# A change to a kernel

A Trainium2 kernel in raw Bass. Each change is traced through the code before it is run; then its result is given, and at the end why.

## The inputs

From the reference program:

~~~python
D_MODEL = 1024
BATCH = 1
SEQ = 512
DEPTH = 1
DN_HEADS = 4
DN_HEAD_DIM = 128
DN_WIDTH = DN_HEADS * DN_HEAD_DIM
DN_CONV = 5
DN_CHUNK = 64
N_DIR = 2
SWA_Q_HEADS = 8
SWA_KV_HEADS = 2
SWA_HEAD_DIM = 64
SWA_WIDTH = SWA_Q_HEADS * SWA_HEAD_DIM
SWA_KV_WIDTH = SWA_KV_HEADS * SWA_HEAD_DIM
WINDOW = 128
BLOCK = 128
ROPE_THETA = 10000.0
EPS = 1e-6
MIX_WIDTH = DN_WIDTH + SWA_WIDTH
SPLITS = (DN_WIDTH, DN_WIDTH, DN_WIDTH, DN_WIDTH, N_DIR * DN_HEADS, N_DIR * DN_HEADS,
          SWA_WIDTH, SWA_KV_WIDTH, SWA_KV_WIDTH, SWA_WIDTH)
IN_WIDTH = 4 * DN_WIDTH + 2 * N_DIR * DN_HEADS + 2 * SWA_WIDTH + 2 * SWA_KV_WIDTH
MIX_WIDTH_2 = D_MODEL
ATT_WIDTH = MIX_WIDTH_2 // 2
GMLP_WIDTH = MIX_WIDTH_2 - ATT_WIDTH
ATT_HEAD_DIM = 64
N_ATT_HEADS = ATT_WIDTH // ATT_HEAD_DIM
N_GMLP_GROUPS = 8
GMLP_GROUP_DIM = GMLP_WIDTH // N_GMLP_GROUPS
CHUNK = 128
Q_BLOCK = 128
D_FF = 2816
CONV_WIDTH = 3
Q_END = ATT_WIDTH
K_END = 2 * ATT_WIDTH
V_END = 3 * ATT_WIDTH
def setup_inputs(seed=0):
    out = dict(first_inputs(seed))
    for name, value in second_inputs(seed + 1).items():
        if name != "x":
            out[name + "_2"] = value
    return out
def setup_inputs(seed=0):
    import zlib
    import numpy as np
    out = dict(_drawn_inputs(seed))
    spreads = {}
    factors = {'norm_w': 3.627,
     'dn_out_norm_w': 5.81,
     'swa_q_norm_w': 8.0,
     'swa_k_norm_w': 8.0,
     'swa_sinks': 8.0,
     'norm_mix_g_2': 3.922,
     'gmlp_norm_g_2': 31.745,
     'norm_ffn_g_2': 13.064,
     'conv_b_2': 27.709,
     'norm_final_g_2': 21.596,
     'b_spatial_2': 4.2,
     'b_forget_2': 3.957}
    for name, (base, spread) in spreads.items():
        noise = np.random.default_rng([zlib.crc32(name.encode()), seed]).standard_normal(out[name].shape)
        drawn = base * np.exp(spread * noise) if base else spread * noise
        out[name] = __import__('jax').numpy.asarray(drawn.astype(out[name].dtype))
    for name, factor in factors.items():
        out[name] = (out[name] * factor).astype(out[name].dtype)
    return out
~~~

## The kernel

This version passes the check below. Parts that the changes do not touch are left out, as marked.

~~~python
import math
import numpy as np
import concourse.bass as bass
from concourse import mybir
F32 = mybir.dt.float32
F32R = mybir.dt.float32r
BF16 = mybir.dt.bfloat16
ALU = mybir.AluOpType
ACT = mybir.ActivationFunctionType
AX = mybir.AxisListType
KB = 1024
BASE = 16512
# ... lines 13 to 65 left out
def const_tile():
# ... lines 67 to 75 left out
    put("ones", 1.0)
# ... lines 77 to 106 left out
    def then_inc(self, sem, n):
        return self
# ... lines 109 to 112 left out
class Mark:
# ... lines 114 to 116 left out
    def up(self, key):
        self.n += 1
        assert self.value.setdefault(key, self.n) == self.n, (self.sem.name, key)
        return self.sem
    def at(self, key):
        return self.sem, self.value.get(key, 1)
# ... lines 123 to 125 left out
    def wait_ge(self, sem, value):
        if self.seen.get(sem.name, 0) < value:
            self.seen[sem.name] = value
            self.e.wait_ge(sem, value)
class Ring:
    def __init__(self, emptied, held, at):
        self.emptied, self.held, self.at = emptied, held, at
    def over(self, ids):
        self.ids, self.i = list(ids), 0
    def take(self, key, by, hold=False):
# ... lines 136 to 139 left out
        assert key not in self.at, key
        self.at[key] = (b, self.emptied[b])
# ... lines 142 to 146 left out
def program(nc, x, xt, wflat, cfd, ppd, prd, wsd, tbd, seld, out):
    psum = [nc.alloc_psum_tensor(f"bank{i}", [128, 512], F32) for i in range(8)]
    def sb(name, shape, dt, kb):
        return nc.alloc_sbuf_tensor_at(name, shape, dt, offset=BASE + int(round(kb * KB)))
    NS = 4
    RAW = [sb(f"raw{i}", [128, 1024], F32, 4 * i) for i in range(NS)]
    WH = [sb(f"wh{i}", [128, 1024], F32R, 16 + 4 * i) for i in range(NS)]
    WL = [sb(f"wl{i}", [128, 1024], F32R, 32 + 4 * i) for i in range(NS)]
    C0 = 48
    CT = sb("consts", [128, NCF], F32, C0)
    PT_ = sb("pparams", [128, NPP], F32, C0 + 12)
    RT = sb("rparams", [128, NPR], F32, C0 + 13.125)
    GAIN = sb("gain", [128, 1024], F32, C0 + 16.25)
    NUb = sb("nub", [128, 128], BF16, C0 + 20.25)
    IDb = sb("idb", [128, 128], BF16, C0 + 20.75)
    M3 = sb("m3", [128, 384], F32, C0 + 21)
    CE = sb("ceps", [128, 2], F32, C0 + 22.5)
    small_at = [C0 + 22.625]
    def small(name, cols, shape=None):
        t = sb(name, shape or [128, cols], F32, small_at[0])
        small_at[0] += ((cols * 4 + 31) // 32 * 32) / KB
        assert small_at[0] <= C0 + 28
        return t
    Z0 = C0 + 28
    def zb(name, shape, dt, kb):
        n = 1
        for s in shape[1:]:
            n *= s
        assert kb + n * (2 if dt == BF16 else 4) / KB <= 131.8, name
        return sb(name, shape, dt, Z0 + kb)
    def cf(name, i=0):
        a, w = CF[name]
        return CT[:, a + 128 * i:a + 128 * (i + 1)] if name == "LM" else CT[:, a:a + w]
# ... lines 180 to 189 left out
    XT = zb("xt", [128, 8, 512], F32, 48)
    RB = zb("rb", [128, 512], F32, 116)
    XS1 = zb("xs1", [128, 4, 1024], F32, 88)
    QK = zb("qk", [128, 8, 512], F32, 48)
    VC = zb("vc", [128, 4, 512], F32, 64)
# ... lines 195 to 200 stand in the diff
    R1 = zb("r1", [128, 512], F32, 122)
    R2 = zb("r2", [128, 512], F32, 124)
    SQQ = zb("sqq", [128, 4, 512], F32, 72)
    SQK = zb("sqk", [128, 4, 128], F32, 80)
    TURN = {what: zb("turn" + what, [128, 2, 4, 64], F32, at) for what, at in (("q", 118), ("k", 120))}
    QHL = [sb(f"qhl{h}", [128, 512], F32R, 2 * h) for h in range(8)]
# ... lines 207 to 209 left out
    SS = [small(f"ss{i}", 4) for i in range(3)]
# ... lines 211 to 214 left out
    BETA, NBETA, NGC, GG, SPA, SPB, GC, GL, EG, EGL, EL, NBEG = (g4(n) for n in (
# ... lines 216 to 219 left out
    SSK = small("ssk", 8, [128, 4, 2])
# ... lines 221 to 231 left out
    def work(i, *at):
        at = dict(zip(("XZ", "DD", "MR", "DT"), at))
# ... lines 234 to 250 left out
    WORK = [work(0, *four_at(zb, 32)), work(1, *four_at(sb, 16)), work(2, *four_at(sb, 32)),
            work(3, (zb, (112, 124)), two_at(zb, 108), two_at(sb, C0 + 16.25), two_at(zb, 104))]
# ... lines 253 to 257 left out
    SCAN = [dict(VB=zb("vb0", [128, 512], F32, 68), KD=zb("kd0", [128, 512], F32, 36),
                 VN=zb("vn0", [128, 512], F32, 40), S=zb("s0", [128, 512], F32, 112)),
            dict(VB=zb("vb1", [128, 512], F32, 70), KD=zb("kd1", [128, 512], F32, 46),
                 VN=zb("vn1", [128, 512], F32, 66), S=zb("s1", [128, 512], F32, 124))]
    WS = sb("ws", [128, 8, 128], F32, C0 + 3)
    TB = sb("tb", [128, 896], F32, C0 + 7)
    SEL = sb("sel", [96, 8, 128], BF16, C0 + 7)
    C3 = sb("c3", [96, 512], BF16, C0 + 10.5)
# ... lines 266 to 302 left out
    def mark(name):
        marks.append(Mark(nc, name))
        return marks[-1]
    const_set = mark("const_set")
    w_hi, w_lo, dense = mark("w_hi"), mark("w_lo"), mark("dense")
# ... lines 308 to 314 stand in the diff
    proj = mark("proj")
    inv_p, inv_a, inv_v, inv_g = mark("inv_p"), mark("inv_a"), mark("inv_v"), mark("inv_g")
    scan_p, scan_a, scan_v, scan_g = mark("scan_p"), mark("scan_a"), mark("scan_v"), mark("scan_g")
    swa_p, swa_a, swa_v, swa_g = mark("swa_p"), mark("swa_a"), mark("swa_v"), mark("swa_g")
    dn_a, dn_v, dn_g = mark("dn_a"), mark("dn_v"), mark("dn_g")
    resid = mark("resid")
    fg_p, fg_a, fg_v = mark("fg_p"), mark("fg_a"), mark("fg_v")
    fa_p, fa_a, fa_v, fa_g, fa_l = mark("fa_p"), mark("fa_a"), mark("fa_v"), mark("fa_g"), mark("fa_l")
    qk_hi, qk_lo, v_lo = mark("qk_hi"), mark("qk_lo"), mark("v_lo")
    gm_p, gm_a, gm_v, gm_g = mark("gm_p"), mark("gm_a"), mark("gm_v"), mark("gm_g")
    ffn_a, ffn_v, act_hi, act_lo = mark("ffn_a"), mark("ffn_v"), mark("act_hi"), mark("act_lo")
    fin_a, fin_v, fin_g = mark("fin_a"), mark("fin_v"), mark("fin_g")
# ... lines 327 to 350 left out
    G, BI = Ring(emptied, held, BANK), Ring(emptied, held, BANK)
    do = lambda *a: ORDER.append(a)
    issued = [NS, 0]
    last_split = [27]
    def w_ahead(u):
        u = min(u, last_split[0], NU - 1)
        while issued[1] <= u:
# ... lines 358 to 360 left out
            do("prep", issued[1])
# ... lines 362 to 365 left out
    def split(which, tb, half):
        G.take((which, tb, half), (x_lo, (which, tb, half)))
        do("split", which, tb, half)
# ... lines 369 to 384 left out
    G.over(range(8))
    do("begin")
    issued[1] = 1
    for k in range(8):
        if k < 2:
            do("prep_half", k)
        do("x_split", k)
        if k % 2:
            w_ahead(k // 2)
    for tb in range(4):
        do("stat", 0, tb)
        do("scale", 0, tb)
    do("masks")
    for u0, by in ((U_Q, lambda tb: (proj, ("q", tb))), (U_KV, lambda tb: (proj, ("v", tb)))):
        for tb in range(4):
            G.take(("tok", u0, tb), by(tb))
        for i in range(4):
# ... lines 402 to 406 left out
            if u0 == U_KV:
                do("rope_sq", i)
# ... lines 409 to 411 left out
        if u0 == U_Q:
            do("rope_tables")
            G.take("rb", (norm_a, "rb"))
            do("rms_row")
    def qk_norm():
        for j in range(8):
            G.take(("qsum", j), (qk_a, ("ln", j)))
            do("qsum", j)
            yield
        for j in range(8):
            do("qexp", j)
# ... lines 423 to 429 left out
    def gates():
# ... lines 431 to 433 left out
        do("gate2")
        yield
    def rope_turn(ids):
        for i in ids:
            G.take(("rope", i), (rope_v, ("lo", i, 1)))
            do("rope_t", i)
            yield
    def invert(cb):
# ... lines 442 to 449 left out
        do("inv_m", cb)
# ... lines 451 to 456 left out
        do("inv_mt", cb)
# ... lines 458 to 463 left out
        for lvl in range(1, 7):
            take(("x", lvl), (inv_v, ("x", cb, lvl)))
            do("inv_x", cb, lvl)
            if lvl == 2:
                do("inv_tri", cb)
            if lvl == 4:
                do("inv_causal", cb)
# ... lines 471 to 473 left out
            do("inv_d", cb, lvl)
# ... lines 475 to 477 left out
        do("inv_x7", cb)
# ... lines 479 to 483 left out
    def swa():
        pieces = 32
        for n in range(pieces + 2):
# ... lines 487 to 497 left out
            if 0 <= n - 2 < pieces:
                do("swa_o", n - 2)
# ... lines 500 to 503 left out
    for j in range(12):
# ... lines 505 to 509 left out
        if j < 9:
            do("conv_rms", j)
            do("conv_copy", j)
        if j:
            do("conv", j - 1)
            do("silu", j - 1)
        if j == 0:
            do("gate_dt")
        if j == 2:
            do("gate_beta")
        if j >= 9:
            do("conv_rms", j)
# ... lines 522 to 526 left out
        if 2 <= j <= 9:
            do("square", j - 2)
        if j in (1, 4):
            step(g2)
    do("conv", 11)
    do("silu", 11)
    G.over((0, 1, 2, 3))
    g1 = in_turn(qk_norm(), *(g for i in range(4) for g in (rope_turn((i,)), to_tokens("v", (i,)))), rope_turn((4,)), to_tokens("k"))
    PREP = {(0, 2): U_SZ + 2, (1, 1): U_SZ + 3, (1, 3): U_Z, (2, 2): U_Z + 1, (3, 0): U_Z + 2, (4, 0): U_Z + 3}
    def tok_pieces(u0, name):
        ids, i = G.ids, G.i
        G.over((0, 1, 2, 3))
        for tb in range(4):
            G.take(("tok", u0, tb), (proj, (name, tb)))
        G.ids, G.i = ids, i
        for n in range(16):
            k, tb = n // 4, n % 4
            do("tok_b", u0, k, "n0", SLOT0, 512, tb)
            if (u0 - U_SZ + k, tb) in PREP:
                w_ahead(PREP[u0 - U_SZ + k, tb])
            if k == 3 and u0 == U_SZ:
                do("tok_end", u0, tb)
# ... lines 549 to 556 stand in the diff
    BI.over((4,))
    gi = [invert(cb) for cb in range(4)]
    gs = swa()
    decays = [(cb, d) for cb in EARLY + LATE for d in range(2)]
    for n in tok_pieces(U_Z, "z"):
# ... lines 562 to 567 left out
        if 7 <= n < 15:
            do("inv_mb", *decays[n - 7])
        if n in (12, 14):
            step(gi[EARLY[n // 2 - 6]])
        if n == 13:
            BANK[("swa", 5)] = (5, emptied[5])
            G.over((6, 7))
            step(gs)
    assert not step(g1)
    for b in (4, 6, 7):
        BANK[("swa", b)] = (b, emptied[b])
    BI.over((0, 1, 2, 3))
# ... lines 580 to 593 left out
    for g in gi:
        assert not step(g)
# ... lines 596 to 600 left out
    BI.over(range(8))
    G = BI
    def take_at(b, key, by):
        BI.over((b,))
# ... lines 605 to 656 left out
    do("z_gain")
# ... lines 658 to 664 left out
    BI.over((2, 4))
    split("m1", 0, 1)
    split("m1", 1, 1)
    scan_qs(1, 3)
    scan_vn(1, 3)
    BI.over((0, 2))
    split("m1", 2, 1)
    split("m1", 3, 1)
# ... lines 673 to 679 left out
    BI.over((2, 4, 0, 1))
# ... lines 681 to 910 left out
    for tb in range(4):
        do("down_last", tb)
        do("finish", tb)
    do("end")
    def x_at(X, which, tb, half):
        slot = slot_of[which]
        a, d_ = slot[half * 4], slot[half * 4 + 2]
        ts = slice(tb * 128, (tb + 1) * 128)
        if slot[half * 4 + 3] == a + 3:
            return X[:, a:a + 4, ts]
        return X[:].rearrange("p (a b) n -> p a b n", b=2)[:, a // 2:d_ // 2 + 1:(d_ - a) // 2, :, ts]
# ... lines 922 to 934 left out
    def sync_engine(e):
        on = On(e)
# ... lines 937 to 949 left out
        def begin():
# ... lines 951 to 972 left out
        def b2_load():
# ... lines 974 to 977 left out
            on.wait_ge(*rope_v.at("ko"))
# ... lines 979 to 995 left out
        def finish(tb):
# ... lines 997 to 1001 left out
        return dict(begin=begin, load=load, x_again=x_again, b2_load=b2_load, twice=twice, gain=gain, finish=finish, end=end)
    def pool_engine(e):
        on = On(e)
        def prep(u):
            n = widths[u]
            on.wait_ge(*w_hi.at(u))
            if u == U_F:
                lo = slice(32, 40)
                wh, raw = (t_[:].rearrange("p (k c) -> p k c", c=128)[:, :, lo] for t_ in (WH[u % NS], RAW[u % NS]))
                e.tensor_tensor(wh, raw, wh.bitcast(F32), ALU.subtract).then_inc(w_lo.up(u), 1)
                return
            e.tensor_tensor(WL[u % NS][:, 0:n], RAW[u % NS][:, 0:n], WH[u % NS][:, 0:n].bitcast(F32), ALU.subtract).then_inc(w_lo.up(u), 1)
        def prep_half(k):
            on.wait_ge(*w_hi.at(0 if k else "first"))
# ... lines 1016 to 1021 stand in the diff
            on.wait_ge(*inv_v.at(("mb0", cb, d)))
            e.tensor_tensor(h3(mb), h3(mb), bc4((cf("SL"), cf("SU"))[d]), ALU.mult).then_inc(inv_g.up(("mb1", cb, d)), 1)
            if d:
                on.wait_ge(*inv_g.at(("mb1", cb, 1)))
                both = W["MB"][0][:]
                e.tensor_tensor(both, both, mb, ALU.add).then_inc(inv_g.up(("mb", cb)), 1)
        def inv_first(cb):
            W = WORK[cb]
            on.wait_ge(*inv_g.at(("m", cb)))
            for d in range(2):
                e.tensor_tensor(h3(W["DD"][:, lower(d)]), h3(raw(cb)), bc4(cf("LM", d)), ALU.mult).then_inc(
                    inv_g.up(("dd", cb, 0, d)), 1)
        def inv_d(cb, lvl):
# ... lines 1035 to 1040 left out
        def inv_tri(cb):
# ... lines 1042 to 1045 left out
            for d in (1, 0):
                e.tensor_tensor(h3(MP[cb][:, d, :]), h3(raw(cb)), bc4(cf(("triL", "triU")[d])), ALU.mult).then_inc(
                    inv_g.up(("mp", cb, d)), 1)
        def inv_x7(cb):
            W = WORK[cb]
            on.wait_ge(*const_set.at("half"))
            for d in range(2):
# ... lines 1053 to 1055 left out
                e.tensor_tensor(h3(W["NH"][d][:]), h3(W["DT"][:, upper(d)].bitcast(F32)), bc4(HALF[:]), ALU.subtract).then_inc(
                    inv_g.up(("nh", cb, d)), 1)
        def inv_causal(cb):
            for d in range(2):
                at = h3(AT[cb][:, d, :])
                on.wait_ge(*inv_v.at(("a0", cb, d)))
                e.tensor_tensor(at, at, bc4(cf(("triU", "triL")[d])), ALU.mult).then_inc(inv_g.up(("a", cb, d)), 1)
        def inv_m(cb):
            r = h3(raw(cb))
            on.wait_ge(*inv_v.at(("m0", cb)))
            e.tensor_tensor(r, r, bc4(cf("ident")), ALU.add).then_inc(inv_g.up(("m", cb)), 1)
        def z_gain():
# ... lines 1068 to 1072 left out
        def swa_o(n):
# ... lines 1074 to 1101 left out
        def fa_low(j):
            on.wait_ge(*x_hi.at(("m2", j)))
            e.tensor_tensor(XL[:, j, :], ATT[:, j, :], XH[:, j, :].bitcast(F32), ALU.subtract).then_inc(fa_l.up(j), 1)
        def gm_w():
            on.wait_ge(s_b2, 48)
            for half in range(2):
                w4 = WS[:, 4 * half:4 * half + 4, :]
                e.tensor_tensor(w4, w4, bc4(cf("triU")), ALU.mult).then_inc(gm_g.up(("w", half)), 1)
        def gm_sq(n):
            on.wait_ge(*proj.at(("vg", n)))
            on.wait_ge(*fg_v.at("lo"))
            if n > 1:
                on.wait_ge(*gm_v.at(("ss", n - 2)))
            e.tensor_tensor(VSQ[n % 2][:], VG[:, n, :], VG[:, n, :], ALU.mult).then_inc(gm_g.up(("sq", n)), 1)
        def gm_gain(tb):
            on.wait_ge(*gm_v.at(("ss", 3)))
            on.wait_ge(s_params, 32)
            e.tensor_tensor(VG[:, tb, :], VG[:, tb, :], pr("gmlp_norm_g_2"), ALU.mult).then_inc(gm_g.up(("gain", tb)), 1)
        def finish(tb):
            if tb == 3:
# ... lines 1122 to 1128 stand in the diff
        def act(out_, in_, f, up, **k):
            return e.activation(out_, in_, f, **k).then_inc(up, 1)
        def begin():
            e.dma_start(RAW[0][:, 0:512], unit0[:, 0:512]).then_inc(s_w_first, 16)
            e.dma_start(PT_[:, 0:8], ppd[:, 0:8]).then_inc(s_gain, 16)
            e.dma_start(CT[:, 0:128], cfd[:, 0:128]).then_inc(s_ident, 16)
            on.wait_ge(*const_set.at("eps"))
            act(CE[:, 1:2], eps, ACT.Sqrt, norm_a.up("table"))
        def prep_half(k):
            on.wait_ge(*(s_w[0] if k else s_w_first, 16))
            act(WH[0][:, k * 512:(k + 1) * 512], RAW[0][:, k * 512:(k + 1) * 512], ACT.Copy, w_hi.up(0 if k else "first"))
        def x_split(k):
            on.wait_ge(s_gain, 16)
            on.wait_ge(s_xt[k], 16)
            act(XH[:, k, :], XT[:, k, :], ACT.Copy, x_hi.up(("n0", k)), scale=pp("norm_w", k))
# ... lines 1144 to 1147 left out
        def prep(u):
# ... lines 1149 to 1156 left out
        def stat(i, tb):
# ... lines 1158 to 1162 left out
            act(XS[:, tb, :], H[:, tb, :], ACT.Square, norm_a.up(("ss", i, tb)), accum_out=SS[i][:, tb:tb + 1])
            on.wait_ge(*norm_a.at(("ss", i, tb)))
            act(RS[i][:, tb:tb + 1], SS[i][:, tb:tb + 1], ACT.Sqrt, norm_a.up(("rms", i, tb)), bias=eps, scale=1.0 / D)
        def split(which, tb, half):
# ... lines 1167 to 1175 left out
        def conv_copy(j):
            b, _ = BANK[("ch", U_CH + j)]
            dst = QK[:, j, :] if j < 8 else VC[:, j - 8, :]
            on.wait_ge(*conv_v.at((j, 0)))
            on.wait_ge(s_params, 32)
            act(dst, psum[b][:, :], ACT.Copy, conv_a.up(j), scale=pp("dn_conv_w", j * 5 + 2))
        def silu(j):
            dst = QK[:, j, :] if j < 8 else VC[:, j - 8, :]
            on.wait_ge(*conv_v.at((j, 4)))
            act(dst, dst, ACT.Silu, conv_s.up(j))
# ... lines 1186 to 1192 stand in the diff
            act(SL8[j][:], psum[b][:, :], ACT.Ln, qk_a.up(("ln", j)), bias=eps)
        def qexp(j):
            on.wait_ge(*qk_a.at(("ln", j)))
            on.wait_ge(*const_set.at("lnq"))
            act(SL8[j][:], SL8[j][:], ACT.Exp, qk_a.up(("exp", j)), scale=-0.5, bias=LNQ[:] if j < 4 else 0.0)
        def to_tok(what, cb):
            b, _ = BANK[(what, cb)]
            on.wait_ge(*tok_p.at((what, cb)))
            on.wait_ge(*qk_v.at(7))
            act((VT if what == "v" else KT)[:, cb, :], psum[b][:, :], ACT.Copy, tok_a.up((what, cb)))
        def gate1():
# ... lines 1204 to 1208 left out
            for d in range(2):
                act(BETA[:, d], bl[:, d], ACT.Exp, gate_a.up(("beta", d)), scale=-1.0)
            on.wait_ge(*gate_v.at("abs"))
            act(SPB[:], SPB[:], ACT.Exp, gate_a.up("exp"), scale=-1.0)
            on.wait_ge(*gate_a.at("exp"))
            act(SPB[:], SPB[:], ACT.Ln, gate_a.up("ln"), bias=1.0)
        def gate2():
# ... lines 1216 to 1220 left out
        def rope_sq(tb):
            on.wait_ge(*proj.at(("q", tb)))
            act(SQQ[:, tb, :], SWR[:, tb, 128:640], ACT.Square, rope_a.up(("sq", tb)))
        def rope_root(tb):
            on.wait_ge(*rope_v.at(("ss", tb)))
            act(SSQ[:, tb, :], SSQ[:, tb, :], ACT.Sqrt, rope_a.up(("root", tb)), bias=eps, scale=1.0 / 64)
        def rope_keys():
            on.wait_ge(*proj.at(("k", 3)))
            act(SQK[:], SWR[:, :, 0:128], ACT.Square, rope_a.up("sqk"))
            on.wait_ge(*rope_v.at("ssk"))
            act(SSK[:], SSK[:], ACT.Sqrt, rope_a.up("rootk"), bias=eps, scale=1.0 / 64)
# ... lines 1232 to 1247 left out
        def tok_end(u0, tb):
# ... lines 1249 to 1251 left out
            r = dict(scale=RS[0][:, tb:tb + 1])
# ... lines 1253 to 1273 left out
        def inv_decay(cb, d):
# ... lines 1275 to 1278 left out
            act(ee, ee, ACT.Exp, inv_a.up(("ee", cb, d)), scale=-1.0)
# ... lines 1280 to 1291 left out
        def inv_d(cb, lvl):
# ... lines 1293 to 1297 left out
        def swa_e(n):
# ... lines 1299 to 1301 left out
            act(PM[n % 2][:, 0:nk], PM[n % 2][:, 0:nk], ACT.Exp, swa_a.up(("p", n)), bias=MX[:, qb, h:h + 1], scale=-1.0,
# ... lines 1303 to 1312 left out
        def kd_first(d):
# ... lines 1314 to 1317 left out
            for h in range(4):
                act(hs(SCAN[d]["KD"], h), hs(KT[:, cb, :], h), ACT.Copy, scan_a.up(("kd", d) if h == 3 else ("kd", d, h)),
                    scale=EGL[:, d, cb, h:h + 1])
# ... lines 1321 to 1333 left out
        def scan_oq(d, r):
            if o_first(d, r):
# ... lines 1336 to 1338 left out
                for h in range(4):
                    act(hs(O[:, cb, :], h), hs(psum[b], h), ACT.Copy, scan_a.up(("oq", d, r) if h == 3 else ("oq", d, r, h)),
                        scale=EG[:, d, cb, h:h + 1])
        def dn_sq(cb):
# ... lines 1343 to 1346 left out
            on.wait_ge(*dn_a.at(("sq", cb, 3)))
# ... lines 1348 to 1360 left out
        def gelu(u0, tb):
# ... lines 1362 to 1364 left out
            if u0 == U_U2:
                on.wait_ge(*gm_v.at(("ss", 3)))
            act(X[:, tb, :], psum[b][:, :], ACT.Gelu_apprx_tanh, proj.up((name, tb)))
        def qk2(j, what):
# ... lines 1369 to 1374 left out
            for i, half in ((0, slice(0, 64)), (1, slice(64, 128))):
                act(X[j % 2][half, i, :], psum[b][half, :], ACT.Copy, qk_hi.up((name, j, i)), scale=1.0 if what else 0.125)
# ... lines 1377 to 1401 left out
        def gm_root():
            on.wait_ge(*gm_v.at(("ss", 3)))
            act(VSS[:], VSS[:], ACT.Sqrt, gm_a.up("root"), bias=eps, scale=1.0 / 64)
        def up_post(j):
            for half, T_, c in ((0, TA, j), (1, TGG, 22 + j)):
# ... lines 1407 to 1413 left out
                act(T_[j % 2][:], psum[b][:, :], ACT.Identity, ffn_a.up((j, half)), scale=pp("conv_w_2", 88 + c), bias=pp("conv_b_2", c))
# ... lines 1415 to 1423 left out
        def finish(tb):
            for n in range(2):
                on.wait_ge(*fin_v.at(("h", tb, n)))
                on.wait_ge(*dense.at((U_DOWN - 1, 0)))
                act(OUT[:, tb, n * 512:(n + 1) * 512], H[:, tb, n * 512:(n + 1) * 512], ACT.Square, fin_a.up(("sq", tb, n)),
                    accum_out=SF[:, tb, n:n + 1])
            on.wait_ge(*fin_v.at(("ss", tb)))
            act(SF[:, tb, 2:3], SF[:, tb, 2:3], ACT.Sqrt, fin_a.up(("rms", tb)), bias=eps, scale=1.0 / D)
            if tb == 3:
                on.wait_ge(*fin_g.at("hg"))
                on.wait_ge(*fin_v.at(("r", 3)))
                act(OUT[:, 3, 0:512], HG[:], ACT.Copy, fin_a.up("out"), scale=SF[:, 3, 2:3])
# ... lines 1436 to 1439 left out
        return dict(begin=begin, x_split=x_split, rms_row=rms_row, prep=prep, prep_half=prep_half, stat=stat, split=split, conv_copy=conv_copy, silu=silu, square=square, qsum=qsum, qexp=qexp, to_tok=to_tok,
                    gate1=gate1, gate2=gate2, rope_sq=rope_sq, rope_root=rope_root, rope_keys=rope_keys, rope_t=rope_t, tok=tok, tok_end=tok_end, z_silu=z_silu, inv_decay=inv_decay, inv_mr=inv_mr,
                    inv_x=inv_x, inv_d=inv_d, swa_e=swa_e, swa_t=swa_t, kd_first=kd_first, scan_v=scan_vn, scan_av=scan_av, scan_oq=scan_oq,
                    dn_sq=dn_sq, forget=forget, cum_a=cum_a, gelu=gelu, qk2=qk2, fa_exp=fa_exp, fa_t=fa_t, fa_o=fa_o_, fa_split=fa_split,
                    gm_root=gm_root, up_post=up_post,
                    a_prep=a_prep, finish=finish)
    def vector_engine(e):
        on = On(e)
        def tt(out_, a, b, op, up):
            return e.tensor_tensor(out_, a, b, op).then_inc(up, 1)
        def ts(out_, a, s1, s2, op0, up, *op1):
            return e.tensor_scalar(out_, a, s1, s2, op0, *op1).then_inc(up, 1)
        def stt(out_, a, s, b, op0, op1, up):
            return e.scalar_tensor_tensor(out_, a, s, b, op0, op1).then_inc(up, 1)
        def begin():
            e.memset(CE[:, 0:1], EPS).then_inc(const_set.up("eps"), 1)
            e.memset(ZERO[:], 0.0).then_inc(const_set.up("zero"), 1)
        def x_split(k):
            on.wait_ge(*x_hi.at(("n0", k)))
            stt(XL[:, k, :], XT[:, k, :], pp("norm_w", k), XH[:, k, :].bitcast(F32), ALU.mult, ALU.subtract, x_lo.up(("n0", k)))
        def scale(i, tb):
# ... lines 1461 to 1468 left out
        def split(which, tb, half):
            b, _ = BANK[(which, tb, half)]
            on.wait_ge(*x_hi.at((which, tb, half)))
            tt(x_at(XL, which, tb, half), x_from(b, which), x_at(XH, which, tb, half).bitcast(F32), ALU.subtract,
               x_lo.up((which, tb, half)))
        def masks():
            on.wait_ge(s_const, 16)
            on.wait_ge(s_ident, 16)
            ts(NUb[:], cf("SU"), NEG, None, ALU.mult, const_set.up("nu"))
            ts(M3[:, 0:128], cf("SL"), NEG, None, ALU.mult, const_set.up("m3a"))
            e.memset(M3[:, 128:256], 0.0).then_inc(const_set.up("m3b"), 1)
# ... lines 1480 to 1485 stand in the diff
        def conv_rms(j):
            p = psum[BANK[("ch", U_CH + j)][0]]
            on.wait_ge(*norm_a.at("rb"))
            on.wait_ge(*dense.at((U_CH + j, 0)))
            tt(p[:, :], p[:, :], RB[:], ALU.mult, conv_v.up((j, 0)))
        def conv(j):
            b, _ = BANK[("ch", U_CH + j)]
            dst = QK[:, j, :] if j < 8 else VC[:, j - 8, :]
            on.wait_ge(*conv_a.at(j))
            for n, i in enumerate((0, 1, 3, 4)):
                lo, hi, sh = max(0, 2 - i), min(T, T + 2 - i), i - 2
                if n:
# ... lines 1498 to 1503 stand in the diff
        def gate_dt():
            dch = lambda ap: ap.rearrange("p c (d h) -> p d c h", d=2)
            dl = dch(BD[:, :, 8:16])
            on.wait_ge(*proj.at(("bd", 3)))
            on.wait_ge(s_params, 32)
# ... lines 1509 to 1513 left out
        def gate_beta():
            on.wait_ge(*gate_a.at(("beta", 1)))
            ts(BETA[:], BETA[:], 1.0, None, ALU.add, gate_v.up("b1"))
# ... lines 1517 to 1519 left out
            ts(NBETA[:], BETA[:], -1.0, None, ALU.mult, gate_v.up("nbeta"))
            on.wait_ge(*gate_v.at("abs"))
            ts(SPA[:], SPA[:], 0.0, None, ALU.max, gate_v.up("pos"))
# ... lines 1523 to 1529 left out
        def gate2():
# ... lines 1531 to 1536 left out
            tt(EGL[:], GL[:], GC[:], ALU.subtract, gate_v.up("egl"))
            ts(NGC[:], GC[:], -1.0, None, ALU.mult, gate_v.up("ngc"))
# ... lines 1539 to 1543 left out
        def rope_tables():
            on.wait_ge(s_const, 16)
            on.wait_ge(s_params, 32)
            cs, sn = (cf(n).rearrange("p (t d) -> p t d", d=64) for n in ("cos", "sin"))
            for what in "qk":
                w = pr(f"swa_{what}_norm_w").unsqueeze(1).broadcast_to([128, 4, 64])
                t_ = TURN[what]
                tt(t_[:, 0], cs, w, ALU.mult, rope_v.up((what, "cos")))
                for o, i in HALVES:
                    tt(t_[:, 1, :, o:o + 32], sn[:, :, o:o + 32], w[:, :, i:i + 32], ALU.mult, rope_v.up((what, "sin", o)))
        def rope_sq(tb):
            on.wait_ge(*rope_a.at(("sq", tb)))
            e.tensor_reduce(SSQ[:, tb, :], SQQ[:, tb, :].rearrange("p (h d) -> p h d", d=64), AX.X, ALU.add).then_inc(
                rope_v.up(("ss", tb)), 1)
        def rope_root(tb):
            on.wait_ge(*rope_a.at(("root", tb)))
            e.reciprocal(SSQ[:, tb, :], SSQ[:, tb, :]).then_inc(rope_v.up(("r", tb)), 1)
        def rope(tb):
# ... lines 1562 to 1564 left out
            on.wait_ge(*rope_v.at(("r", tb)))
            tt(x, x, SSQ[:, tb, :].unsqueeze(2).broadcast_to([128, 8, 64]), ALU.mult, rope_v.up(("s", tb)))
            on.wait_ge(*rope_v.at(("s", tb)))
            tt(r1, x, table(0), ALU.mult, rope_v.up(("c", tb)))
            for o, i in HALVES:
                tt(r2[:, :, o:o + 32], x[:, :, i:i + 32], table(1)[:, :, o:o + 32], ALU.mult, rope_v.up(("sn", tb, o)))
            on.wait_ge(*rope_v.at(("sn", tb, 32)))
            tt(x.rearrange("p (i g) d -> p g i d", g=2), r1.rearrange("p (g i) d -> p g i d", g=2),
               r2.rearrange("p (g i) d -> p g i d", g=2), ALU.add, rope_v.up(("qo", tb)))
        def rope_keys():
            on.wait_ge(*rope_a.at("sqk"))
            e.tensor_reduce(SSK[:], SQK[:].rearrange("p t (h d) -> p t h d", d=64), AX.X, ALU.add).then_inc(rope_v.up("ssk"), 1)
        def rope_k():
# ... lines 1578 to 1580 left out
            e.reciprocal(SSK[:], SSK[:]).then_inc(rope_v.up("rk"), 1)
            on.wait_ge(*rope_v.at("rk"))
            tt(krows, krows, SSK[:].unsqueeze(3).broadcast_to([128, 4, 2, 64]), ALU.mult, rope_v.up("sk"))
            on.wait_ge(*rope_v.at("sk"))
            tt(r1, krows, table(0), ALU.mult, rope_v.up("ck"))
            for o, i in HALVES:
                tt(r2[:, :, :, o:o + 32], krows[:, :, :, i:i + 32], table(1)[:, :, :, o:o + 32], ALU.mult, rope_v.up(("snk", o)))
            on.wait_ge(*rope_v.at(("snk", 32)))
            tt(krows, r1, r2, ALU.add, rope_v.up("ko"))
        def rope_t(i):
            b, _ = BANK[("rope", i)]
            for g in range(2):
                rows = slice(64 * g, 64 * g + 64)
                on.wait_ge(*rope_a.at(("hi", i, g)))
                if i < 4:
                    q = QHL[4 * g + i]
                    tt(q[64 - 64 * g:128 - 64 * g, :], psum[b][rows, :], q[rows, :].bitcast(F32), ALU.subtract, rope_v.up(("lo", i, g)))
                else:
                    for half in range(2):
                        at = slice(64 * half, 64 * half + 64)
                        tt(KLL[g][at, :], psum[b][rows, :], KHH[g][at, :].bitcast(F32), ALU.subtract,
                           rope_v.up(("lo", i, g) if half else ("lo2", i, g)))
# ... lines 1603 to 1609 left out
        def inv_mb(cb, d):
# ... lines 1611 to 1622 left out
        def inv_m(cb):
# ... lines 1624 to 1630 left out
        def inv_mt(cb):
# ... lines 1632 to 1640 left out
        def inv_d(cb, lvl):
# ... lines 1642 to 1652 left out
        def inv_x7(cb):
# ... lines 1654 to 1665 left out
        def swa_s(n):
# ... lines 1667 to 1671 left out
            on.wait_ge(*const_set.at("nsink"))
# ... lines 1673 to 1679 left out
        def swa_o(n):
# ... lines 1681 to 1749 left out
        def tok(u0, i, which, ks, n):
# ... lines 1751 to 1753 left out
            if i == 3 and u0 == U_V2:
                for tb in range(4):
# ... lines 1756 to 1759 left out
                    tt(v4[:, :, 1, 0:64], p4[:, :, 1], v4[:, :, 1, 64:128].bitcast(F32), ALU.subtract, v_lo.up((tb, 1)))
        def resid_(u0, tb, n):
            add_h(u0, tb, n, (u0 + 3, tb))
        def fa_const():
            on.wait_ge(*rope_v.at("ko"))
            e.memset(C3[:], 0.0).then_inc(fg_v.up("c3"), 1)
        def forget():
# ... lines 1767 to 1773 left out
            ts(LF[:], LF[:], 0.0, None, ALU.min, fg_v.up("neg"))
            on.wait_ge(*fg_v.at("neg"))
            on.wait_ge(*fg_a.at("ln"))
            tt(LF[:], LF[:], LG[:], ALU.subtract, fg_v.up("lf"))
        def cum_b():
# ... lines 1779 to 1785 left out
            tt(LG[:], LF[:], hi, ALU.subtract, fg_v.up("d1"))
# ... lines 1787 to 1791 left out
            tt(LG[:], LG[:], LF[:], ALU.subtract, fg_v.up("d2"))
# ... lines 1793 to 1796 left out
        def qk2(j, what):
# ... lines 1798 to 1801 left out
            if what == 0:
                q = QS[j % 2]
                on.wait_ge(*qk_hi.at(("q", j, 0)))
                stt(q[64:128, 0, :], top, 0.125, q[0:64, 0, :].bitcast(F32), ALU.mult, ALU.subtract, qk_lo.up(("q", j, 0)))
                on.wait_ge(*qk_hi.at(("q", j, 1)))
                stt(q[0:64, 1, :], bot, 0.125, q[64:128, 1, :].bitcast(F32), ALU.mult, ALU.subtract, qk_lo.up(("q", j)))
            else:
                k, l = KH2[j % 2], KL2[j % 2]
                on.wait_ge(*qk_hi.at(("k", j, 0)))
                tt(l[0:64, 0, :], top, k[0:64, 0, :].bitcast(F32), ALU.subtract, qk_lo.up(("k", j, 0)))
                on.wait_ge(*qk_hi.at(("k", j, 1)))
                tt(l[64:128, 1, :], bot, k[64:128, 1, :].bitcast(F32), ALU.subtract, qk_lo.up(("k", j)))
# ... lines 1814 to 1822 left out
        def fa_t(n):
# ... lines 1824 to 1827 left out
            tt(pt_at(PTL, qb), pt_from(n), pt_at(PTH, qb).bitcast(F32), ALU.subtract, fa_v.up(("pt", n)))
# ... lines 1829 to 1833 left out
        def fa_last():
            on.wait_ge(*x_hi.at(("m2", 3)))
            tt(XL[:, 3, :], ATT[:, 3, :], XH[:, 3, :].bitcast(F32), ALU.subtract, x_lo.up(("m2", 3)))
        def gm_sum(n):
            on.wait_ge(*gm_g.at(("sq", n)))
            e.tensor_reduce(VSS[:, n, :], VSQ[n % 2][:].rearrange("p (g n) -> p g n", g=8), AX.X, ALU.add).then_inc(gm_v.up(("ss", n)), 1)
# ... lines 1840 to 1867 left out
        def a_prep(k):
            on.wait_ge(*act_hi.at(k))
            tt(AL[k % NA][:], AC[:, k, :], AH[k % NA][:].bitcast(F32), ALU.subtract, act_lo.up(k))
        def finish(tb):
# ... lines 1872 to 1877 left out
            on.wait_ge(*fin_a.at(("sq", tb, 1)))
            tt(rr, SF[:, tb, 0:1], SF[:, tb, 1:2], ALU.add, fin_v.up(("ss", tb)))
            on.wait_ge(*fin_a.at(("rms", tb)))
            e.reciprocal(rr, rr).then_inc(fin_v.up(("r", tb)), 1)
            on.wait_ge(*fin_v.at(("r", tb)))
            on.wait_ge(s_gain, 64)
# ... lines 1884 to 1890 stand in the diff
                    fa_norm=fa_norm, fa_t=fa_t, fa_o=fa_o_, fa_last=fa_last, gm_sum=gm_sum, gm_rec=gm_rec, gm_norm=gm_norm, gm=gm, up_post=up_post, a_prep=a_prep,
                    finish=finish)
    def tensor_engine(e):
        on = On(e)
        def mm(o, l, r_, start, stop, part=False):
            return e.matmul(o, l, r_, start=start, stop=stop, skip_group_check=part)
        def mm3(o, lh, ll, rh, rl, start, stop):
            mm(o, lh, rh, start, False)
            mm(o, lh, rl, False, False)
            return mm(o, ll, rh, False, stop)
        def tr(o, in_):
            return e.transpose(o, in_, cf("ident")[0:in_.shape[0], 0:in_.shape[0]])
# ... lines 1903 to 1907 left out
        def split(which, tb, half):
# ... lines 1909 to 1939 left out
        def narrow(which):
# ... lines 1941 to 1943 left out
            for k in range(8):
# ... lines 1945 to 1947 left out
                mm(p[:, :], WH[u % NS][:, c], XH[:, k, :], k == 0, False)
                t = mm(p[:, :], WH[u % NS][:, c], XL[:, k, :], False, k == 7)
# ... lines 1950 to 1983 left out
        def begin():
            on.wait_ge(*const_set.at("zero"))
            for _ in range(3):
                mm(psum[7][:, :], ZERO[:, 0:128], ZERO[:], True, True)
# ... lines 1988 to 2015 left out
                    on.wait_ge(*x_lo.at(("n2", tb, k // 4)))
                c = slice(k * 128, (k + 1) * 128)
                t = mm3(p[:, tsl], WH[u % NS][:, c], WL[u % NS][:, c], XH[:, k, tsl], XL[:, k, tsl], k == 0, k == 7)
            if half:
                t.then_inc(dense.up((u, 0)), 1)
# ... lines 2021 to 2028 stand in the diff
                on.wait_ge(*conv_s.at(11))
            else:
                on.wait_ge(*qk_v.at(7))
            for h in range(4):
                t = tr(hs(p, h), (VC[:, h, cb * 128:(cb + 1) * 128] if what == "v" else QK[:, 4 + h, cb * 128:(cb + 1) * 128]))
            t.then_inc(tok_p.up((what, cb)), 1)
        def gate2():
# ... lines 2036 to 2038 left out
            mm(p[:, 0:16], cf("triU"), fl(GG[:, 0]), True, True)
            mm(p[:, 16:32], cf("triL"), fl(GG[:, 1]), True, True)
            mm(p[:, 32:64], cf("ones"), GG[:].rearrange("p d c h -> p (d c h)"), True, True).then_inc(gate_p.up("sum"), 1)
        def rope_t(i):
            p = bank(("rope", i))
            for tb in range(4):
                on.wait_ge(*rope_v.at("ko" if i == 4 else ("qo", tb)))
# ... lines 2046 to 2055 left out
        def inv_k(cb):
            cs = slice(cb * 128, (cb + 1) * 128)
            p = bank(("inv", cb, "k"))
            on.wait_ge(*qk_v.at(7))
            for h in range(4):
                t = mm(hs(p, h), QK[:, 4 + h, cs], QK[:, 4 + h, cs], True, True)
            t.then_inc(inv_p.up(("k", cb)), 1)
        def inv_q(cb):
            cs = slice(cb * 128, (cb + 1) * 128)
            p = bank(("inv", cb, "q"))
            for h in range(4):
                t = mm(hs(p, h), QK[:, 4 + h, cs], QK[:, h, cs], True, True)
            t.then_inc(inv_p.up(("q", cb)), 1)
        def inv_mt(cb):
# ... lines 2070 to 2074 left out
        def wide(p, l, r_, h):
            c = slice(h * 128, h * 128 + (192 if h < 3 else 128))
            return mm(p[:, c], sub(l, h), r_[:, c], True, True, True)
        def inv_x(cb, lvl):
# ... lines 2079 to 2082 left out
            for h in range(4):
                n = 128 if h == 3 else 192 if lvl < 6 else 256
                t = mm(p[:, h * 128:h * 128 + n], sub(W["MR"], h), mixed(W["DT"], 1 << lvl, h, n), True, True, True)
            t.then_inc(inv_p.up(("x", cb, lvl)), 1)
        def inv_d(cb, lvl):
# ... lines 2088 to 2095 left out
        def inv_x7(cb):
            W = WORK[cb]
            for d in range(2):
# ... lines 2099 to 2101 left out
                for h in range(4):
                    t = mm(hs(p, h), MP[cb][:, d, h * 128:(h + 1) * 128], sub(W["DT"][:, upper(d)], h).bitcast(F32), True, True)
# ... lines 2104 to 2113 left out
        def swa_s(n):
# ... lines 2115 to 2120 left out
            else:
                p = bank(("swa", 5))
                on.wait_ge(*rope_v.at(("lo", 4, 1)))
            for K, last in ((KHH[g], False), (KLL[g], True)):
                t = mm(p[:, 0:nk], QHL[h][:, qb * 128:(qb + 1) * 128], K[:, k0 * 128:k0 * 128 + nk], not last, last)
# ... lines 2126 to 2137 left out
        def swa_o(n):
# ... lines 2139 to 2204 left out
        def fa_s(n):
# ... lines 2206 to 2209 left out
            if n < 2:
                bank(("fa", FA_S[n]))
                on.wait_ge(*fg_v.at("sel"))
                on.wait_ge(*const_set.at("id"))
# ... lines 2214 to 2222 left out
            mm(p[:, nk - 128:nk], IDb[:], NUb[:], False, True, True).then_inc(fa_p.up(("s", n)), 1)
# ... lines 2224 to 2279 left out
        return dict(begin=begin, split=split, ch=ch, narrow=narrow, ch_part=ch_part, tok=tok, tok_first=tok_first, tok_a=tok_a, tok_b=tok_b, last0=last0, last=last, pair=pair, qsum=qsum, to_tok=to_tok,
                    gate2=gate2, rope_t=rope_t, inv_decay=inv_decay, inv_k=inv_k, inv_q=inv_q, inv_mt=inv_mt, inv_x=inv_x, rms_row=rms_row,
                    inv_d=inv_d, inv_x7=inv_x7, inv_t=inv_t, swa_s=swa_s, swa_t=swa_t, swa_o=swa_o, scan_ks=scan_ks, scan_qs=scan_qs, scan_v=scan_vn,
# ... lines 2283 to 2313 left out
        at, w = PP[name]
# ... lines 2315 to 2324 left out
    return dict(x=x, xt=np.ascontiguousarray(x[0].T), wflat=pack_weights(mats), cf=const_tile(), pp=pp, pr=pr, ws=ws,
                tb=tri_big(), sel=sel_tile())
# ... lines 2327 to 2339 left out
~~~

## The check

Each version is built for the chip and then run in the instruction-level simulator with its race detector on. The run must end, and the outputs must be finite and agree with the reference within bounds. A version can fail by a data race, a semaphore race, a deadlock, NaN or inf, wrong values, a read of memory that it has not written, or a refusal by the build. The simulator fills memory that was never written with NaN and refuses most reads of bytes that still belong to an earlier tile.

## Change 1, to the kernel above

~~~diff
--- before.py
+++ after.py
@@ -195,6 +195,10 @@
     KT = zb("kt", [128, 4, 512], F32, 72)
     VT = zb("vt", [128, 4, 512], F32, 80)
     SL8 = [zb(f"sl{j}", [128, 512], F32, 72 + 2 * j) for j in range(8)]
+    SQH = [zb(f"sqh{j}", [128, 512], F32R, 32 + 2 * j) for j in range(8)]
+    ONES = sb("onesr", [128, 128], F32R, small_at[0])
+    assert small_at[0] + 0.5 <= C0 + 28
+    SQL = [zb(f"sql{j}", [128, 512], F32R, 72 + 2 * j) for j in range(8)]
     MIX = zb("mix", [128, 4, 1024], F32, 88)
     SWR = zb("swr", [128, 4, 640], F32, 104)
     SV = zb("sv", [128, 4, 128], F32, 114)
@@ -308,7 +312,7 @@
     norm_a, norm_v, norm_p = mark("norm_a"), mark("norm_v"), mark("norm_p")
     turned, x_hi, x_lo = mark("turned"), mark("x_hi"), mark("x_lo")
     conv_a, conv_v, conv_s = mark("conv_a"), mark("conv_v"), mark("conv_s")
-    qk_p, qk_a, qk_v = mark("qk_p"), mark("qk_a"), mark("qk_v")
+    qk_p, qk_a, qk_v, qk_g, sq_v = mark("qk_p"), mark("qk_a"), mark("qk_v"), mark("qk_g"), mark("sq_v")
     tok_p, tok_a = mark("tok_p"), mark("tok_a")
     gate_p, gate_a, gate_v = mark("gate_p"), mark("gate_a"), mark("gate_v")
     rope_p, rope_a, rope_v = mark("rope_p"), mark("rope_a"), mark("rope_v")
@@ -549,8 +553,11 @@
             if k == 3 and u0 == U_Z:
                 do("tok_end", u0, tb)
             yield n
-    G.over((6, 7, 5, 4))
+    G.over((6, 7, 4, 5))
     for n in tok_pieces(U_SZ, "sz"):
+        if n < 4:
+            do("sq_low", 2 * n)
+            do("sq_low", 2 * n + 1)
         if 3 <= n < 9:
             step(g1, 2)
     G.over((6, 7, 5))
@@ -1016,6 +1023,10 @@
             cols = slice(k * 512, (k + 1) * 512)
             e.tensor_tensor(WL[0][:, cols], RAW[0][:, cols], WH[0][:, cols].bitcast(F32), ALU.subtract).then_inc(
                 w_lo.up(0 if k else "first"), 1)
+        def square(j):
+            on.wait_ge(*conv_s.at(j))
+            on.wait_ge(*rope_v.at(("ss", 3) if j < 4 else "ssk"))
+            e.tensor_tensor(SL8[j][:], QK[:, j, :], QK[:, j, :], ALU.mult).then_inc(qk_g.up(j), 1)
         def inv_mb(cb, d):
             W = WORK[cb]
             mb = W["MB"][d][:]
@@ -1122,7 +1133,7 @@
                 on.wait_ge(*fin_v.at(("h", 3, 0)))
                 on.wait_ge(s_gain, 64)
                 e.tensor_tensor(HG[:], H[:, 3, 0:512], GAIN[:, 0:512], ALU.mult).then_inc(fin_g.up("hg"), 1)
-        return dict(finish=finish, prep=prep, prep_half=prep_half, inv_mb=inv_mb, inv_m=inv_m, inv_mt=inv_first, inv_d=inv_d, inv_tri=inv_tri, inv_x7=inv_x7, inv_causal=inv_causal, z_gain=z_gain, swa_o=swa_o,
+        return dict(finish=finish, square=square, prep=prep, prep_half=prep_half, inv_mb=inv_mb, inv_m=inv_m, inv_mt=inv_first, inv_d=inv_d, inv_tri=inv_tri, inv_x7=inv_x7, inv_causal=inv_causal, z_gain=z_gain, swa_o=swa_o,
                     vb_first=vb_first, scan_vb=scan_vb, scan_kd=scan_kd, gm_w=gm_w, gm_sq=gm_sq, gm_gain=gm_gain, fa_norm=fa_norm, fa_low=fa_low)
     def scalar_engine(e):
         on = On(e)
@@ -1186,7 +1197,7 @@
         def square(j):
             on.wait_ge(*conv_s.at(j))
             on.wait_ge(*rope_v.at(("ss", 3) if j < 4 else "ssk"))
-            act(SL8[j][:], QK[:, j, :], ACT.Square, qk_a.up(("sq", j)))
+            act(SQH[j][:], QK[:, j, :], ACT.Square, qk_a.up(("sq", j)))
         def qsum(j):
             b, _ = BANK[("qsum", j)]
             on.wait_ge(*qk_p.at(j))
@@ -1480,6 +1491,7 @@
             ts(M3[:, 256:384], cf("SU"), NEG, None, ALU.mult, const_set.up("m3"))
             e.tensor_copy(IDb[:], cf("ident")).then_inc(const_set.up("id"), 1)
             ts(HALF[:], cf("ident"), 0.5, None, ALU.mult, const_set.up("half"))
+            e.memset(ONES[:], 1.0).then_inc(const_set.up("ones"), 1)
             e.memset(LNQ[:], -0.5 * math.log(128.0)).then_inc(const_set.up("lnq"), 1)
             on.wait_ge(s_params, 32)
             ts(NSINK[:], pr("swa_sinks"), -1.0, None, ALU.mult, const_set.up("nsink"))
@@ -1498,6 +1510,10 @@
                     on.wait_ge(*conv_v.at((j, n)))
                 stt(dst[:, lo:hi], psum[b][:, lo + sh:hi + sh], pp("dn_conv_w", j * 5 + i), dst[:, lo:hi], ALU.mult, ALU.add,
                     conv_v.up((j, n + 1)))
+        def sq_low(j):
+            on.wait_ge(*qk_a.at(("sq", j)))
+            on.wait_ge(*qk_g.at(j))
+            tt(SQL[j][:], SL8[j][:], SQH[j][:].bitcast(F32), ALU.subtract, sq_v.up(j))
         def qexp(j):
             on.wait_ge(*qk_a.at(("exp", j)))
             tt(QK[:, j, :], QK[:, j, :], SL8[j][:], ALU.mult, qk_v.up(j))
@@ -1884,7 +1900,7 @@
             for n in range(tb // 3, 2):
                 c = slice(n * 512, (n + 1) * 512)
                 stt(OUT[:, tb, c], H[:, tb, c], rr, GAIN[:, c], ALU.mult, ALU.mult, fin_v.up(("out", tb, n)))
-        return dict(begin=begin, x_split=x_split, conv_rms=conv_rms, scale=scale, split=split, masks=masks, conv=conv, qexp=qexp, gate_dt=gate_dt, gate_beta=gate_beta, gate2=gate2, rope_tables=rope_tables, rope_sq=rope_sq,
+        return dict(begin=begin, x_split=x_split, conv_rms=conv_rms, scale=scale, split=split, masks=masks, conv=conv, sq_low=sq_low, qexp=qexp, gate_dt=gate_dt, gate_beta=gate_beta, gate2=gate2, rope_tables=rope_tables, rope_sq=rope_sq,
                     rope_root=rope_root, rope=rope, rope_keys=rope_keys, rope_k=rope_k, rope_t=rope_t, inv_decay=inv_decay, inv_mb=inv_mb, inv_q=inv_q, inv_m=inv_m,
                     inv_mt=inv_mt, inv_x=inv_x, inv_d=inv_d, inv_x7=inv_x7, inv_t=inv_t, swa_s=swa_s, swa_o=swa_o,
                     scan_ks=scan_ks, scan_s=scan_s, scan_oq=scan_oq, scan_out=scan_out, dn_mul=dn_mul, tok=tok, resid=resid_, fa_const=fa_const, forget=forget, cum_b=cum_b, qk2=qk2, fa_s=fa_s,
@@ -2021,8 +2037,11 @@
         def qsum(j):
             p = bank(("qsum", j))
             on.wait_ge(s_const, 16)
+            on.wait_ge(*const_set.at("ones"))
             on.wait_ge(*qk_a.at(("sq", j)))
-            mm(p[:, :], cf("ones"), SL8[j][:], True, True).then_inc(qk_p.up(j), 1)
+            mm(p[:, :], ONES[:], SQH[j][:], True, False)
+            on.wait_ge(*sq_v.at(j))
+            mm(p[:, :], ONES[:], SQL[j][:], False, True).then_inc(qk_p.up(j), 1)
         def to_tok(what, cb):
             p = bank((what, cb))
             if what == "v":
~~~

### Trace

1. The diff in order.
 - Allocation: `SQH[j]` F32R at zb 32+2j (32 to 48). `ONES` [128,128] F32R, 512 bytes, at `small_at[0]`. `SQL[j]` at zb 72+2j, the bytes of `SL8[j]`.
 - Marks `qk_g` and `sq_v` are added.
 - `G.over((6, 7, 5, 4))` becomes `(6, 7, 4, 5)`. `sq_low` is issued in pairs at n<4 of the U_SZ pieces.
 - Pool gains `square(j)`, which writes `SL8[j]` and increments `qk_g`.
 - The Pool return dict gains `square`.
 - The scalar `square` now writes `SQH[j]`.
 - `masks` memsets `ONES` to 1.0.
 - Vector `sq_low(j)` writes `SQL[j]` and increments `sq_v`.
 - The vector return dict gains `sq_low`.
 - `qsum` becomes two F32R matmuls with `ONES` as the stationary operand.

2. Operand legality. `ONES`, `SQH` and `SQL` are all F32R, written by VectorE and ScalarE. Pool's `square` reads and writes SBUF only, so the rule that GpSimd has no PSUM access, which the Trainium skill's PSUM page states, is not touched. The pair `start=True, stop=False` then `False, True` on one [128,512] F32 bank is one group of 2 KiB. Nothing is refused here.

3. `SL8`/`SQL` sharing. For j=0, Pool writes zb 72..74 after `conv_s.at(0)` and `rope_v.at(("ss", 3))`, so the `SQQ` readers are done. For j=4, zb 80..82 held `SQK`, and the wait is on `"ssk"`. `sq_low` waits for `qk_a ("sq", j)` and `qk_g.at(j)`, then subtracts in place at equal addresses. The second matmul waits `sq_v.at(j)`. ScalarE's `Ln` into `SL8[j]` waits `qk_p.at(j)`, which sits on the last matmul. That chain is closed for j=0, 4 and 7.

4. Does an issue order make a cycle? `square` for j=0..7 is issued in conv trips 2 to 9, after `silu(j)` at trip j+1. `sq_low` 0,1 goes at n=0, 2,3 at n=1, 4,5 at n=2 and 6,7 at n=3. `step(g1, 2)` begins at n=3 and lies after the `sq_low` lines of the same trip. Each wait points to an earlier entry in `ORDER`, so no cycle appears. The new bank order is still served by `take` with `emptied[b]`: the eight `qsum` steps use 6,7,4,5 twice, and the later wait for bank 4 comes from the same table.

5. `SQH` at zb 32..48. `WORK[0]` from `four_at(zb, 32)` and `SCAN` (36, 40, 46) are later tenants. `qsum` finishes at U_SZ n=6, and `inv_mb` begins at U_Z n=7. ScalarE's `Ln` waits for each `qk_p` before it goes on. Earlier tenants of those bytes are in lines left out, so that side cannot be settled here.

6. `ONES` placement. The helper `small` reads `small_at[0]`, allocates there, then adds the rounded size. The new line is `ONES = sb("onesr", [128, 128], F32R, small_at[0])`: plain `sb`, which does not advance the counter. The assert after it checks only the upper limit, `C0 + 28`. Question: do any `small` calls come after it? Yes: `SS = [small(f"ss{i}", 4) for i in range(3)]`, then `BETA, NBETA, NGC, ...` from `g4`, and `SSK = small("ssk", 8, ...)` all stand lower in the file. The first `small` after `ONES` therefore starts at exactly the first byte of `ONES`.

7. How far the overlap reaches. `ONES` covers 512 bytes per partition. Each `ss{i}` takes 16 bytes, rounded to 32, so three take 96. If nothing in the omitted lines just before them allocates small tiles, 416 bytes remain for what follows `SS`. A gate tile read as `[:, d, cb, h]` has 2·4·4 = 32 columns, or 128 bytes. The definition of `RS` is in a left-out line; as a four-column statistic beside `SS` it probably falls inside. No new name check protects these bytes, since aliasing by offset is how this kernel works and `alloc_sbuf_tensor_at` already accepts it for `SL8`/`KT`.

8. Who touches these bytes, and when. `stat(0, tb)` on ScalarE writes `SS[0][:, tb]` by `accum_out`, then writes `RS[0][:, tb]` with `Sqrt`. `scale(0, tb)` follows, then `masks` runs `e.memset(ONES[:], 1.0)` over them on VectorE. After that, `tok_end` on ScalarE uses `r = dict(scale=RS[0][:, tb:tb + 1])`, first for U_Q. The factor 1/rms has by then been, or is being, replaced with 1.0.

9. Does anything order that ScalarE read against the memset? `const_set.at("ones")` is awaited by `qsum` on TensorE alone. The printed waits of ScalarE between `stat` and the U_Q tokens name no VectorE event later than `masks`; `conv_v` waits start only in the conv loop. Some waits of `tok_end` are left out, but a wait for the scaled `RS` would name `scale`, which lies before the memset on VectorE. The Trainium skill's overview says that engines run in parallel and meet only through semaphores, and that unsynced access to one memory is a hazard. So the memset against ScalarE's read of `RS[0]` is an unordered write and read.

10. The other direction. `BETA` and the tiles near it are written during conv trips, before `qsum` at U_SZ n=3. Any of them inside the 512 bytes changes columns of the ones matrix, so the sum of squares would be weighted wrongly. Those are ordered in part by the conv chain, so a race is less likely there. `RS[0]` at 1.0 alone would also spoil every U_Q, U_KV and gate projection.

11. Weighing. The chains for `SQH`, `SQL`, the bank order and the two-matmul group hold in the printed lines. The overlap of `ONES` with the small tiles is certain from `small_at[0]` not being advanced. It first bites at the memset in `masks`, with the U_Q readers of the row statistics unordered against it, and the detector should report that before outputs are compared. A refused read of bytes that belong to another tile is the second candidate, should the hidden layout place only ordered tiles inside the 512 bytes.

Verdict before the run: it fails with a data race (chance of passing: 5 in 100).

### Result

The version was refused by the build.

~~~text
AssertionError: memset: ap has dtype dt.float32r, which MEMSET cannot write (the compiler back end fails NEFF generation with NCC_IXCG864, an ISA check); memset a float32 bitcast of the access pattern instead, ap.bitcast(dt.float32), which fills it with the constant's float32 bits (a float32r matmul truncates the low 12 mantissa bits of whatever the tile holds)
  line 2320, in program: @block.vector
  line 2322, in _: run(vector_engine, e)
  line 2308, in run: steps[name](*a)
  line 1494, in masks: e.memset(ONES[:], 1.0).then_inc(const_set.up("ones"), 1)
~~~

## Trying a fix

The message refuses `e.memset(ONES[:], 1.0)`, line 1494 in `masks`: its destination has dtype float32r, which MEMSET cannot write. The change set this off by declaring `ONES` as F32R and filling it by memset. Steps 2 and 8 accepted that line.

A float32 bitcast of the destination would end only this refusal. Step 6 shows a second fault in the same tile: `small_at[0]` is not advanced, so `SS` starts on the first byte of `ONES`, and the memset overwrites row statistics. The repair must supply an F32R stationary operand of ones in bytes of its own. `cf("ones")` already holds 1.0 and multiplied `SL8[j]` before the change, behind `s_const`. Viewing it as F32R needs neither memset nor space, whereas room for 512 more bytes among the small tiles depends on left-out lines.

~~~diff
--- before.py
+++ after.py
@@ -197,6 +197,4 @@
     SL8 = [zb(f"sl{j}", [128, 512], F32, 72 + 2 * j) for j in range(8)]
     SQH = [zb(f"sqh{j}", [128, 512], F32R, 32 + 2 * j) for j in range(8)]
-    ONES = sb("onesr", [128, 128], F32R, small_at[0])
-    assert small_at[0] + 0.5 <= C0 + 28
     SQL = [zb(f"sql{j}", [128, 512], F32R, 72 + 2 * j) for j in range(8)]
     MIX = zb("mix", [128, 4, 1024], F32, 88)
@@ -1492,5 +1490,4 @@
             e.tensor_copy(IDb[:], cf("ident")).then_inc(const_set.up("id"), 1)
             ts(HALF[:], cf("ident"), 0.5, None, ALU.mult, const_set.up("half"))
-            e.memset(ONES[:], 1.0).then_inc(const_set.up("ones"), 1)
             e.memset(LNQ[:], -0.5 * math.log(128.0)).then_inc(const_set.up("lnq"), 1)
             on.wait_ge(s_params, 32)
@@ -2038,9 +2035,9 @@
             p = bank(("qsum", j))
             on.wait_ge(s_const, 16)
-            on.wait_ge(*const_set.at("ones"))
+            ones = cf("ones").bitcast(F32R)
             on.wait_ge(*qk_a.at(("sq", j)))
-            mm(p[:, :], ONES[:], SQH[j][:], True, False)
+            mm(p[:, :], ones, SQH[j][:], True, False)
             on.wait_ge(*sq_v.at(j))
-            mm(p[:, :], ONES[:], SQL[j][:], False, True).then_inc(qk_p.up(j), 1)
+            mm(p[:, :], ones, SQL[j][:], False, True).then_inc(qk_p.up(j), 1)
         def to_tok(what, cb):
             p = bank((what, cb))
~~~

The refused memset and the overlapping tile both disappear, and 1.0 has no low mantissa bits for an F32R matmul to truncate. `s_const` still orders the constants before `qsum`. Two risks remain: a build rule against a float32 tile, filled by DMA, read as F32R, and earlier tenants of `SQH` at zb 32 to 48 in left-out lines. The printed waits for `SQL` and the two-matmul group hold, so passing is the likelier outcome. Chance of passing: 72 in 100.

The patched version was refused by the build.

~~~text
DOES NOT COMPILE: [INTERNAL_ERROR] [NCC_INLA001] Unhandled exception with message: === BIR verification failed ===
Reason: Instruction output is consumed by FP32r matmult I-4634 but is not rounded to FP32r
Instruction: I-304
Opcode: DMACopy
Instruction Source: (DMACopy: I-304)Source Kernel "kernel:"File "kernel.py",line 971
Output index: 0
Argument AP:
Access Pattern: [[2304,128],[1,2176]]
Offset: 128
Memory Location: {consts_61}@SB<0,65664>(128x9216)#Internal DebugInfo: <consts_61||[128, 2304]>
[cut]
~~~

### A second try, on top of the first

The first try ended the memset refusal, but its patch fell short: the new message concerns the substituted operand. I-304, a DMACopy from line 971, fills `consts_61`; its output feeds FP32r matmult I-4634 but "is not rounded to FP32r". `cf("ones").bitcast(F32R)` relabelled bytes that a DMA had written as F32, and that is the line at fault.

One repair is an F32R tile written by a compute engine, outside the small tiles. `ONES` returns, filled in `masks` by `tensor_copy` from `cf("ones")`, behind that step's `s_const` wait. The message gives consts 9216 bytes, so they end at `C0 + 9`; `TB` ends at `C0 + 10.5`, `C3` at `C0 + 11.5`, and `PT_` starts at `C0 + 12`. The gap holds exactly 512 bytes. The message is cut after its `Memory Location` line.

~~~diff
--- before.py
+++ after.py
@@ -197,4 +197,5 @@
     SL8 = [zb(f"sl{j}", [128, 512], F32, 72 + 2 * j) for j in range(8)]
     SQH = [zb(f"sqh{j}", [128, 512], F32R, 32 + 2 * j) for j in range(8)]
+    ONES = sb("onesr", [128, 128], F32R, C0 + 11.5)
     SQL = [zb(f"sql{j}", [128, 512], F32R, 72 + 2 * j) for j in range(8)]
     MIX = zb("mix", [128, 4, 1024], F32, 88)
@@ -1490,4 +1491,5 @@
             e.tensor_copy(IDb[:], cf("ident")).then_inc(const_set.up("id"), 1)
             ts(HALF[:], cf("ident"), 0.5, None, ALU.mult, const_set.up("half"))
+            e.tensor_copy(ONES[:], cf("ones")).then_inc(const_set.up("ones"), 1)
             e.memset(LNQ[:], -0.5 * math.log(128.0)).then_inc(const_set.up("lnq"), 1)
             on.wait_ge(s_params, 32)
@@ -2035,9 +2037,9 @@
             p = bank(("qsum", j))
             on.wait_ge(s_const, 16)
-            ones = cf("ones").bitcast(F32R)
+            on.wait_ge(*const_set.at("ones"))
             on.wait_ge(*qk_a.at(("sq", j)))
-            mm(p[:, :], ones, SQH[j][:], True, False)
+            mm(p[:, :], ONES[:], SQH[j][:], True, False)
             on.wait_ge(*sq_v.at(j))
-            mm(p[:, :], ones, SQL[j][:], False, True).then_inc(qk_p.up(j), 1)
+            mm(p[:, :], ONES[:], SQL[j][:], False, True).then_inc(qk_p.up(j), 1)
         def to_tok(what, cb):
             p = bank((what, cb))
~~~

All three matmul operands now come from compute instructions with F32R outputs, and `const_set` orders the copy before `qsum`. The 512 bytes meet no printed tile, so the row statistics stay intact. A tile in the left-out lines could still use `C0 + 11.5`, and earlier tenants of zb 32 to 48 under `SQH` stay unseen; either could bring a race that the build refusals hid. The printed ordering makes passing likely. Chance of passing: 79 in 100.

The patched version passed the check.

The pass confirms that an F32R tile filled by `tensor_copy` satisfies both build rules and meets no conflict that the check detects at `C0 + 11.5`; it was not run on a chip. The patch cures the fault and gives up no part of the change. No run tested the overlap with the small tiles alone. "`SS` starts on the first byte" guesses that left-out lines 207 to 209 allocate nothing small. That the memset overwrites row statistics is not shown either: the place of `RS` is not printed, and the build stopped before any run.

## Why change 1 failed

The deciding rule pairs opcode with destination dtype, and it comes from the builder's own message. Before the change `qsum` read float32 constants, and no printed memset wrote a tile that a printed line declares F32R. The first try met a second build rule: the output of the DMA that filled the constants, which an FP32r matmul consumes, is not rounded to FP32r, so relabelling that float32 tile is not enough.

On a chip. The build refuses this version, so no program exists and nothing reaches a chip.

The trace in hindsight. Step 2 went wrong. It set down "`ONES`, `SQH` and `SQL` are all F32R, written by VectorE and ScalarE" and closed with "Nothing is refused here". It checked the engine and the memory but never the opcode against the dtype. The printed code gave a hint: the memsets shown in the kernel target `CE`, `ZERO`, `M3`, `LNQ` or `C3`, none declared F32R in a printed line, while printed F32R tiles are filled by `act`, `tt`, `stt` or Pool's `tensor_tensor`. The new line was the only printed memset of an F32R tile.

Steps 6 to 10 found a real overlap, since `small_at[0]` is not advanced; the patched version removes it by moving `ONES` to `C0 + 11.5`. Steps 8, 9 and 11 go further than the print allows: step 7 only supposes that `RS` lies within the 512 bytes, yet steps 8 and 9 treat it as fact and step 11 expects the race detector to report it. Step 11 also ranked faults of the run without first closing the build, which comes before any run.

Step 8 spoke of `tok_end` "first for U_Q", and step 9 built on it; the printed calls of `tok_end` are for `U_SZ` and `U_Z`, and a call for `U_Q` could only stand in left-out lines. Before the printed calls ScalarE waits in `conv_copy` on `conv_v`, which VectorE raises after the memset, so for them the unordered read of step 9 does not hold.

To carry over. When a change adds a `memset` on a tile declared `F32R`, check the opcode against the destination dtype, not only the engine and memory: this builder refuses MEMSET on a float32r access pattern, while `tensor_copy` into such a tile passed. Its message offers a memset of a float32 bitcast, which no run here tried. A bitcast to F32R of a float32 tile filled by DMA from a kernel input does not make it fit for an FP32r matmul: the build refuses it, since the output that the matmul consumes is not rounded to FP32r by the instruction that writes it.
